# A change to a kernel

A Trainium2 kernel in raw Bass. Each change is traced through the code before it is run; then its result is given, and at the end why.

## The inputs

From the reference program:

~~~python
D_MODEL = 2048
BATCH = 1
SEQ = 256
DEPTH = 1
GRID_W = 64
CTX_LEN = 256
N_MIXERS = 3
N_MOD = 6
MLP_HIDDEN = 4 * D_MODEL
NORM_EPS = 1e-6
FNET_GROUPS = 8
FNET_GROUP_DIM = D_MODEL // FNET_GROUPS
HGRN_EXPAND = 128
HGRN_HEADS = D_MODEL // HGRN_EXPAND
HGRN_DK = HGRN_EXPAND
HGRN_DV = D_MODEL // HGRN_HEADS
HGRN_F = HGRN_HEADS * HGRN_DK
HGRN_CHUNK = 16
DIFF_HEAD_DIM = 128
DIFF_HEADS = D_MODEL // (2 * DIFF_HEAD_DIM)
DIFF_V_DIM = 2 * DIFF_HEAD_DIM
Q_BLOCK = 128
ROPE_BASE = 10000.0
F32 = jnp.float32
HEAD_DIM = 128
D_MIX = D_MODEL
GLA_HEADS = D_MIX // 2 // HEAD_DIM
GLA_DK = HEAD_DIM // 2
GLA_DV = HEAD_DIM
GLA_RANK = 16
GLA_TAU = 16.0
GLA_CHUNK = 64
FOX_HEADS = D_MIX // 4 // HEAD_DIM
FOX_BLOCK = 128
MEM_HEADS = 4
MEM_TOKENS = 256
N_OUT_HEADS = GLA_HEADS + FOX_HEADS + MEM_HEADS
D_FF = 4 * D_MODEL
EPS = 1e-6
_drawn_inputs = setup_inputs
def setup_inputs(seed=0):
    out = dict(first_inputs(seed))
    for name, value in second_inputs(seed + 1).items():
        if name != "x":
            out[name + "_2"] = value
    return out
def setup_inputs(seed=0):
    import zlib
    import numpy as np
    out = dict(_drawn_inputs(seed))
    spreads = {}
    factors = {'b_mod': 3.461,
     'attn_norm_g_2': 3.87,
     'fox_q_norm_g_2': 8.0,
     'fox_k_norm_g_2': 8.0,
     'mem_norm_g_2': 8.0,
     'mem_q_norm_g_2': 8.0,
     'mem_k_norm_g_2': 8.0,
     'out_norm_g_2': 6.7,
     'mlp_norm_g_2': 12.086}
    for name, (base, spread) in spreads.items():
        noise = np.random.default_rng([zlib.crc32(name.encode()), seed]).standard_normal(out[name].shape)
        drawn = base * np.exp(spread * noise) if base else spread * noise
        out[name] = __import__('jax').numpy.asarray(drawn.astype(out[name].dtype))
    for name, factor in factors.items():
        out[name] = (out[name] * factor).astype(out[name].dtype)
    return out
~~~

## The kernel

This version passes the check below. Parts that the changes do not touch are left out, as marked.

~~~python
from contextlib import ExitStack
import concourse.bass as bass
import numpy as np
from concourse import mybir
F32 = mybir.dt.float32
F32R = mybir.dt.float32r
U8 = mybir.dt.uint8
ALU = mybir.AluOpType
ACT = mybir.ActivationFunctionType
AX = mybir.AxisListType
P = 128
D = 2048
S = 256
HALVES = S // P
KT = D // P
FF = 4 * D
GC = 512
CH = 8
RAW = 8
FIRST = 12
QT = FF // D
# ... lines 22 to 27 stand in the diff
G1_QUADS = tuple(n for n in range(32) if n // QUAD not in (1, 7))
SH1_QUADS = tuple(n for n in range(32) if n // QUAD in (2, 6))
SH2_QUADS = tuple(n for n in range(32) if n // QUAD in (1, 2, 4, 5))
# ... lines 31 to 39 left out
VROW = dict(c=0, ng0=16, ng2=32, attn=48, mem=64, mlp=80, out=96, gab=112, fqg=116, fkg=117, mqg=118, mkg=119)
VROWS = 120
def program(nc, x, c, w_mod, b_mod, norm_g, w_mlp_in, w_mlp_out, fnet_w_out, mem, attn_g, w_in, gla_w2, gla_b,
# ... lines 43 to 45 left out
    with ctx:
        sems = {}
        def sem(name):
            if name not in sems:
                sems[name] = ctx.enter_context(nc.semaphore(name))
            return sems[name]
        BASE = 16512
        KB = 1024
        O_WH, O_RAW = 0, 32 * KB
        O_H, O_XT, O_U, O_Y = 80 * KB, 96 * KB, 128 * KB, 160 * KB
# ... lines 56 to 58 left out
        def at(name, shape, dt, offset):
            return nc.alloc_sbuf_tensor_at(name, shape, dt, offset=BASE + offset)
        def const(name, shape, dt, size=4):
            n = int(np.prod(shape[1:])) * size
            t = at(name, shape, dt, const_at[0])
            const_at[0] += (n + 31) // 32 * 32
            assert const_at[0] <= 207 * KB + 800
            return t
        raw = at("raw", [P, FIRST, MODC], F32, O_RAW)
        raw_y = at("raw_y", [P, 4, MODC], F32, O_Y)
        raw_u = at("raw_u", [P, 2, MODC], F32, O_U + 24 * KB)
        wh = at("wh", [P, CH, 2, GC], F32R, O_WH)
        wl = at("wl", [P, FIRST, 2, GC], F32R, O_RAW)
        wl_u = at("wl_u", [P, 2, 2, GC], F32R, O_U + 24 * KB)
        h = at("h", [P, HALVES, D], F32, O_H)
        xt = at("xt", [P, KT, 2, S], F32R, O_XT)
        u = at("u", [P, KT, 2, S], F32R, O_U)
        y = at("y", [P, HALVES, D], F32, O_Y)
        acc = [at(f"acc{i}", [P, D], F32, o) for i, o in enumerate((O_ACC0, O_ACC1))]
        tmp = at("tmp", [P, 4, S], F32, O_TMP)
        slot = at("slot", [P, MODC], F32, O_SLOT)
        xn = at("xn", [P, 2, HALVES, D], F32R, O_U)
        junk = at("junk", [P, D], F32, O_U)
        acc2 = at("acc2", [P, D], F32, O_U + 16 * KB)
        x1t = at("x1t", [P, KT, S], F32, O_U)
# ... lines 84 to 90 stand in the diff
        rbc = at("rbc", [P, S], F32, O_SLOT + 2 * KB)
        zt = at("zt", [P, HALVES, GC], F32, O_RAW + RAW * 4 * KB)
        tok = at("tok", [P, HALVES, GC], F32, O_TMP)
        dfth = at("dfth", [P, 2, 2 * S], F32R, O_TMP)
        dftl = at("dftl", [P, 2, 2 * S], F32R, O_SLOT)
        AU = O_U
        qg, kg, bg, eg, qd, kd, soff = (at(n, [P, 4, S], F32, AU + i * 4 * KB)
                                        for i, n in enumerate(("qg", "kg", "bg", "eg", "qd", "kd", "soff")))
        gat, ffz, fft, fc = (at(n, [64, S], F32, AU + (28 + i) * KB) for i, n in enumerate(("gat", "ffz", "fft", "fc")))
        wsh = at("wsh", [P, KT, 64], F32R, AU + 16 * KB)
        wsl = at("wsl", [P, KT, 64], F32R, AU + 20 * KB)
        pf = at("pf", [P, 8, S], F32, AU + 16 * KB)
        pm = at("pm", [P, 8, S], F32, AU + 24 * KB)
        fq, fk, fv, mq = (at(n, [P, 4, S], F32, O_H + i * 4 * KB) for i, n in enumerate(("fq", "fk", "fv", "mq")))
        pt = at("pt", [P, 4, 2, S], F32, O_H)
        ot = at("ot", [P, 4, HALVES, GC], F32, O_Y)
        sd = at("sd", [P, 16, P], F32, O_Y + 8 * KB)
# ... lines 108 to 110 left out
        w2 = at("w2", [16, GC], F32, O_ACC1 + 4 * KB)
        mk = at("mk", [P, 4, S], F32, O_ACC1)
        mv = at("mv", [P, HALVES, GC], F32, O_ACC1 + 4 * KB)
        mask = at("mask", [P, HALVES, S], F32, O_SLOT)
        fcq = at("fcq", [P, 8], F32, O_SLOT + 3 * KB)
        head_sq = [at(f"head_sq{i}", [P, 8, P], F32, O_RAW + RAW * 4 * KB + i * 8 * KB) for i in range(2)]
        fcb = at("fcb", [P, 4, S], F32, O_RAW + RAW * 4 * KB + 4 * KB)
        bias = at("bias", [P, 8, S], F32, O_RAW + RAW * 4 * KB + 8 * KB)
        ident = const("ident", [P, P], F32)
        ones = const("ones", [P, P], F32)
        vrow = const("vrow", [P, P], F32)
        vt = const("vt", [P, VROWS], F32)
        lmask = const("lmask", [P, 8, P], U8, 1)
# ... lines 124 to 135 stand in the diff
        mk_dram = nc.dram_tensor("mk_spill", [P, 4 * S], F32).ap()
        mv_dram = nc.dram_tensor("mv_spill", [P, HALVES * GC], F32).ap()
        fc_dram = nc.dram_tensor("fc_spill", [4, S], F32).ap()
        h_dram = nc.dram_tensor("h_spill", [P, HALVES * D], F32).ap()
        def rows(w):
            return w.rearrange("(kt p) n -> p kt n", p=P)
        def flat(ap):
            return ap.rearrange("p a b -> p (a b)")
        def v(name, n=1, i=0):
            return vt[:, VROW[name] + i:VROW[name] + i + n]
# ... lines 146 to 150 left out
        C_ML1 = C_SH2 + MODN + HEAD
        G_MEM, G_FN, G_ML1 = 0, 2, 2 + GQ
# ... lines 153 to 158 stand in the diff
                ("chunk", 2), ("tile", 22), ("tile", 23), ("chunk", 3), ("tile", 24), ("chunk", 4), ("tile", 25), ("tile", 26),
                ("chunk", 5), ("tile", 27), ("chunk", 6), ("tile", 28), ("tile", 29), ("tile", 30), ("tile", 31), ("chunk", 7)]
# ... lines 161 to 210 left out
        def row_loads(engine, part):
            vec_rows = [("c", c[0], KT), ("ng0", norm_g[0, 0], KT), ("ng2", norm_g[0, 2], KT), ("attn", attn_g, KT),
# ... lines 213 to 217 left out
            for dst, src in rows_of[part::2]:
                engine.dma_start(dst, src).then_inc(sem(f"rows_in{part}"), 16)
        block = ctx.enter_context(nc.Block())
        @block.sync
        def _(sp):
            def load(cc, view):
                s, use = slot_of(cc)
                before = USES[s][use - 2] if use > 1 else None
                if before in CHUNK_AT:
                    sp.wait_ge(sem("chunk_used"), CHUNK_AT[before] + 1)
# ... lines 228 to 234 stand in the diff
            def raw_slot(s, view):
                return tile_at(s) if len(view.shape) == 2 else tile_at(s).rearrange("p (t n) -> p t n", t=2)
            def mod_view(vec, n):
                kt, half = mod_part(n)
                return w_mod[0, kt * P:(kt + 1) * P, vec * D + half * MODC:vec * D + (half + 1) * MODC]
            def weight(w, i, col):
                return rows(w)[:, 2 * i:2 * i + 2, col:col + GC]
            sp.dma_start(y[:, :, :], mem[0].rearrange("(a p) d -> p a d", p=P)).then_inc(sem("mem_in"), 16)
            row_loads(sp, 1)
            sp.dma_start(h[:, :, :], x[0].rearrange("(a p) d -> p a d", p=P)).then_inc(sem("x_in"), 16)
# ... lines 245 to 272 left out
            def ring_group(m0, view_of, part=range(CH)):
                for i in part:
                    sp.wait_ge(sem("chunk_used"), m0 + (i - RAW + 1))
# ... lines 276 to 301 left out
            def store(g, half=slice(0, HALVES)):
                cols = slice(g * GC, (g + 1) * GC)
                sp.dma_start(out[0].rearrange("(a p) d -> p a d", p=P)[:, half, cols], h[:, half, cols]).then_inc(sem("stored"), 16)
            for g in range(GQ - 1):
                sp.wait_ge(sem("evacuated"), G_ML2 + 2 * QT * GQ - GQ + g + 1)
                store(g)
            sp.wait_ge(sem("half_out"), 2)
            store(GQ - 1, slice(0, 1))
            sp.wait_ge(sem("evacuated"), G_ML2 + 2 * QT * GQ)
            store(GQ - 1, slice(1, HALVES))
            sp.wait_ge(sem("stored"), 16 * (GQ + 1))
        @block.gpsimd
        def _(pool):
            pool.memset(ones[:, :], 1.0).then_inc(sem("const_set"), 1)
            pool.memset(eps[:, :], EPS).then_inc(sem("const_set"), 1)
            def seed(n, a, vec):
# ... lines 318 to 320 left out
                pool.dma_start(t[0:1, :], b_mod[0:1, vec * D:(vec + 1) * D]).then_inc(sem(f"acc{a}_seeded"), 16)
# ... lines 322 to 330 left out
            pool.dma_start(mk_dram, flat(mkt[:, :, :])).then_inc(sem("mk_spilled"), 16)
            pool.wait_ge(sem("evacuated"), 2)
# ... lines 333 to 339 stand in the diff
            seed(5, 2, 3)
            pool.wait_ge(sem("evacuated"), G_ML1)
            seed(6, 0, 5)
            with pool.Fori(0, QT * GQ) as n2:
                for half in range(2):
# ... lines 345 to 348 left out
                    pool.dma_start(slot[:, :], rows(w_mod[0])[:, bass.ds(n2, 1), 5 * D + half * MODC:5 * D + (half + 1) * MODC]
# ... lines 350 to 364 left out
            pool.dma_start(h_dram, flat(h[:, :, :])).then_inc(sem("h_spilled"), 16)
# ... lines 366 to 370 left out
            pool.dma_start(flat(mk[:, :, :]), mk_dram).then_inc(sem("mkv_in"), 16)
            pool.dma_start(flat(mv[:, :, :]), mv_dram).then_inc(sem("mkv_in"), 16)
# ... lines 373 to 381 left out
            pool.dma_start(flat(h[:, :, :]), h_dram).then_inc(sem("h_back"), 16)
        @block.tensor
        def _(pe):
            mm = nc.tensor.matmul
            def T_chunk(G, i, wide, s, split, beside=None, bank=None, at=None):
# ... lines 387 to 389 left out
                def high(t, j):
                    kt = 2 * i + t
                    mm(ps[:, 4 * par + j, :], wh[:, at, t, j * P:(j + 1) * P], flat(xt[:, kt, :, :]), start=kt == 0, stop=kt == KT - 1,
                       skip_group_check=True)
# ... lines 394 to 433 left out
            def transposes(build, src, rounds=range(4), drained=None):
                for half in range(HALVES):
                    pe.wait_ge(sem("dg_ready"), 2 * build + half + 1)
                for r in rounds:
                    if build == 0 and r:
                        pe.wait_ge(sem("xt_ready"), r)
                    elif r >= 2:
                        if drained is None:
# ... lines 442 to 452 left out
            for part in range(2):
                pe.wait_ge(sem(f"rows_in{part}"), 16 * ((N_ROWS + 1 - part) // 2))
# ... lines 455 to 474 left out
            def mod_sum(a, bank, halves=(0, 1), kts=None, end=True):
                for kt in kts or range(8 * halves[0], 8 * halves[-1] + 8):
                    last = mm(ps[:, bank, kt:kt + 1], (acc[0], acc[1], acc2)[a][:, kt * P:(kt + 1) * P], ones[:, 0:1], start=True, stop=True,
                              skip_group_check=True)
                if end:
                    last.then_inc(sem("mod_mm"), 1)
            def keep_busy(n, bank):
                for _ in range(n):
                    mm(ps[:, bank, 0:P], ident[:, :], ident[:, :], start=True, stop=True)
            def tok_bank(g):
                return 4 if g == 7 else 4 + 2 * (g % 2)
            def dft_tokens(g, beside=None):
                if g >= 2:
# ... lines 488 to 498 stand in the diff
                                beside(n)
                last.then_inc(sem("dft_t"), 1)
# ... lines 501 to 535 left out
            for i in range(CH):
# ... lines 537 to 544 left out
                N_chunk(G_MEM + 1, i, xt, False, *early(CH + i), beside={
                    1: sum_pair(0, 7, range(4)), 2: sum_pair(0, 7, range(4, 8)), 5: sum_pair(1, 1, range(4))}.get(i))
                sh1_rows(CH + i)
                if i == 3:
                    pe.wait_ge(sem("mksq_ready"), 1)
                    pe.wait_ge(sem("tok_out"), 7)
# ... lines 551 to 570 stand in the diff
            pe.wait_ge(sem("mk_ln"), 1)
# ... lines 572 to 581 stand in the diff
            pe.wait_ge(sem("rows_folded"), 5)
            def gate_rows(k, banks, a=0):
                for n, b in enumerate(banks):
                    last = mm(ps[:, b, :], ones[:, :], acc[a][:, n * GC:(n + 1) * GC], start=True, stop=True)
                last.then_inc(sem("gate_mm"), 1)
# ... lines 587 to 596 stand in the diff
            pe.wait_ge(sem("slot_used"), 2)
            for n in (KT - 1, MODN - 1):
                pe.wait_ge(*mod_used(mod_c(C_FN, n)))
# ... lines 600 to 885 left out
        def _(act):
# ... lines 887 to 894 left out
            def hi(i, landed, used):
# ... lines 896 to 898 left out
                A(flat(wh[:, i, :, :]), tile_at(landed[0]), ACT.Copy).then_inc(sem("w_hi"), 1)
# ... lines 900 to 908 left out
            def root(n):
                act.wait_ge(sem("ssm_ready"), n)
                A(srt[:, :], ssm[:, :], ACT.Sqrt, bias=eps[:, 0:1], scale=1.0 / D).then_inc(sem("rooted"), 1)
# ... lines 912 to 920 left out
            A(vtmp[:, :], v("c", KT), ACT.Exp, scale=-1.0).then_inc(sem("c_exp"), 1)
# ... lines 922 to 935 left out
            A(xn[:, 0, 0, :], h[:, 0, :], ACT.Copy, scale=rstd[:, 0:1]).then_inc(sem("xn_hi"), 1)
            act.wait_ge(sem("consts_in"), 16 * N_CONSTS)
            A(dfth[:, :, :], dft_raw[:, :, :], ACT.Copy).then_inc(sem("dft_hi"), 1)
            A(xn[:, 0, 1, :], h[:, 1, :], ACT.Copy, scale=rstd[:, 1:2]).then_inc(sem("xn_hi"), 1)
            xt_hi(0, v("mem", KT), (1,))
            def tok_out(g):
# ... lines 942 to 948 stand in the diff
                    hi_static(0)
                    hi_static(1)
# ... lines 951 to 958 left out
            A(flat(mksq[:, :, :]).rearrange("p (b n) -> p b n", b=2), ps[:, 0:2, :], ACT.Square).then_inc(sem("mksq_ready"), 1)
            A(flat(mkt[:, :, :]).rearrange("p (b n) -> p b n", b=2), ps[:, 0:2, :], ACT.Copy).then_inc(sem("evacuated"), 1)
            for m in range(CH + 4, 2 * CH):
                hi_static(m)
                if m == 2 * CH - 3:
                    act.wait_ge(sem("mk_mm"), 1)
                    A(flat(mksq[:, :, :]).rearrange("p (b n) -> p b n", b=2), ps[:, 4:6, :], ACT.Ln, bias=eps[:, 0:1],
                      scale=1.0 / P).then_inc(sem("mk_ln"), 1)
                    act.wait_ge(sem("mk_ln"), 1)
                    A(mksq[:, :, :], mksq[:, :, :], ACT.Exp, scale=-0.5).then_inc(sem("mk_root"), 1)
            act.wait_ge(sem("chunk_used"), 2 * CH)
# ... lines 970 to 1001 stand in the diff
            A(tmp[:, 0, 0:1], eps[:, 0:1], ACT.Sqrt)
            for g in range(GQ):
# ... lines 1004 to 1013 left out
            def h_squares(n0, ns=range(4), piece=1):
                for n in ns:
                    a, b = divmod(n, 2)
                    act.wait_ge(sem("h_piece"), n0 + piece * (n + 1))
                    A(flat(tmp[:, :, :]), h[:, a, b * 1024:(b + 1) * 1024], ACT.Square,
# ... lines 1019 to 1023 left out
            for r in range(4):
                act.wait_ge(sem("turned"), 4 + r + 1)
                for j in range(4):
                    kt = 4 * r + j
                    last = A(x1t[:, kt, :], ps[:, 4 + 2 * (r % 2) + j // 2, (j % 2) * S:(j % 2 + 1) * S], ACT.Copy,
                             scale=a2[:, kt:kt + 1])
# ... lines 1030 to 1043 left out
            def out_hi(g):
                def step(j):
                    if j == 1:
                        act.wait_ge(sem("turned"), 12 + g + 1)
                        for n in range(4):
                            kt = 4 * g + n
                            last = A(xt[:, kt, 0, :], ps[:, 6 + n // 2, (n % 2) * S:(n % 2 + 1) * S], ACT.Copy,
                                     scale=v("mlp", 1, kt))
                        last.then_inc(sem("xt_hi"), 1)
                return step
            def mlp_quarter(G0, ups, q, first=None, last=False):
                def up(p, e, between=None):
# ... lines 1056 to 1058 left out
                    A(tmp[:, :, :], ps[:, b0:b0 + 4, S:2 * S], ACT.Copy).then_inc(sem("up_lo"), 1)
                    act.wait_ge(sem("up_sq"), q * 4 + p * 2 + (ups + e + 1))
                    A(u[:, bass.ds(p * 8 + 4 * e, 4), 0, :], tmp[:, :, :], ACT.Copy).then_inc(sem("u_hi"), 1)
                def first_pair():
# ... lines 1063 to 1071 left out
                    A(tmp[:, :, :], ps[:, 0:4, S:2 * S], ACT.Copy).then_inc(sem("up_lo"), 1)
                    act.wait_ge(sem("up_sq"), 1)
                    A(u[:, 0:4, 0, :], tmp[:, :, :], ACT.Copy).then_inc(sem("u_hi"), 1)
# ... lines 1075 to 1078 left out
                    A(flat(tmp[:, :, :]).rearrange("p (b n) -> p b n", b=2), ps[:, 6:8, :], ACT.Copy).then_inc(sem("up_lo"), 1)
                    act.wait_ge(sem("evacuated"), G0 + 2)
                    A(u[:, 4:8, 0, :], tmp[:, :, :], ACT.Copy).then_inc(sem("u_hi"), 1)
# ... lines 1082 to 1116 left out
            def last_squares(a):
# ... lines 1118 to 1121 left out
                A(flat(tmp[:, 0:2, :]), y[:, a, D - GC:], ACT.Square, accum_out=ssq[:, a, 3:4]).then_inc(sem("ysq"), 1)
            def raw_hi(r, js=range(4)):
                act.wait_ge(sem("turned"), 8 + r + 1)
                for j in js:
                    kt = 4 * r + j
                    last = A(xt[:, kt, 0, :], ps[:, RAW_TURN[r] + j // 2, (j % 2) * S:(j % 2 + 1) * S], ACT.Copy,
                             scale=v("attn", 1, kt))
# ... lines 1129 to 1150 left out
            A(wsh[:, :, :], wsr[:, :, :], ACT.Copy).then_inc(sem("ws_hi"), 1)
            def lvl_exp(n):
                act.wait_ge(sem("lvl_d"), n + 1)
                A(eg[:, :, :], eg[:, :, :], ACT.Exp, scale=1.0 / GLA_TAU).then_inc(sem("lvl_e"), 1)
            def head_factor(name, ready, value, bank, scale_of):
# ... lines 1156 to 1168 left out
                A(factor[name][:, :], factor[name][:, :], ACT.Ln, bias=eps[:, 0:1], scale=1.0 / P).then_inc(sem("head_ln"), 1)
                act.wait_ge(sem("head_ln"), n)
                A(factor[name][:, :], factor[name][:, :], ACT.Exp, scale=-0.5).then_inc(sem("head_root"), 1)
# ... lines 1172 to 1176 left out
            def head_in(name, dst, bank, gain):
                act.wait_ge(sem("tok_turn"), HEAD_INS.index(name) + 1)
                A(flat(dst[:, :, :]).rearrange("p (b n) -> p b n", b=2), ps[:, bank:bank + 2, :], ACT.Copy,
                  scale=v(gain)).then_inc(sem("head_in"), 1)
            def gate_hi(n):
                act.wait_ge(sem("gate_turn"), n + 1)
                for j in range(4):
                    last = A(u[:, 4 * n + j, 0, :], ps[:, GATE_BANK[n] + j // 2, (j % 2) * S:(j % 2 + 1) * S], ACT.Copy,
                             scale=v("out", 1, 4 * n + j))
# ... lines 1186 to 1199 left out
            def gate_exp(k):
# ... lines 1201 to 1203 left out
                A(gt[:, :, :], gt[:, :, :], ACT.Exp, scale=-1.0).then_inc(sem("gate_e"), 1)
# ... lines 1205 to 1267 left out
        def _(dve):
            V = nc.vector
            steps = [0]
            def link(ins):
                steps[0] += 1
                ins.then_inc(sem("dve_step"), 1)
                dve.wait_ge(sem("dve_step"), steps[0])
            def lo(i, s, hi_value):
                dve.wait_ge(sem("w_hi"), hi_value)
                V.tensor_tensor(flat(low_at(s)), tile_at(s), flat(wh[:, i, :, :]).bitcast(F32),
                                ALU.subtract).then_inc(sem("w_lo"), 1)
# ... lines 1279 to 1286 left out
            def gemv(vec, c0, n, a):
# ... lines 1288 to 1296 left out
                V.scalar_tensor_tensor(out=t, in0=tile_at(s), scalar=siluc[:, kt:kt + 1], in1=t,
                                       op0=ALU.mult, op1=ALU.add).then_inc(mod_used(mod_c(c0, n))[0], 1)
            folds = [0]
            def fold(vec, c0, half, a, bank):
# ... lines 1301 to 1304 left out
                V.scalar_tensor_tensor(out=t, in0=ps[:, bank:bank + 2, :], scalar=1.0 / QP, in1=t,
                                       op0=ALU.mult, op1=ALU.add).then_inc(sem("rows_folded"), 1)
                folds[0] += 1
                summed[vec, half] = (sem("rows_folded"), folds[0])
            def mean(parts, n, done, value, half=slice(0, HALVES), meanwhile=None):
                dve.wait_ge(sem(done), value)
                V.tensor_reduce(ssm[:, half], ssq[:, half, 0:parts], AX.X, ALU.add).then_inc(sem("ssm_ready"), 1)
# ... lines 1312 to 1338 left out
            V.tensor_tensor(siluc[:, :], v("c", KT), vtmp[:, :], ALU.mult).then_inc(sem("silu_ready"), 1)
            dve.wait_ge(sem("silu_ready"), 1)
            V.tensor_copy(silu32[:, :, :], siluc[:, :].rearrange("p (k o) -> p k o", o=1).to_broadcast([P, KT, QP])).then_inc(sem("silu_ready"), 1)
# ... lines 1342 to 1345 left out
            def normed_lo(a):
                dve.wait_ge(sem("xn_hi"), a + 1)
                V.scalar_tensor_tensor(out=xn[:, 1, a, :], in0=h[:, a, :], scalar=rstd[:, a:a + 1],
                                       in1=xn[:, 0, a, :].bitcast(F32), op0=ALU.mult,
                                       op1=ALU.subtract).then_inc(sem("xn_lo"), 1)
            for n in range(MODN):
                if n == 6:
# ... lines 1353 to 1356 left out
                    V.tensor_tensor(dftl[:, :, :], dft_raw[:, :, :], dfth[:, :, :].bitcast(F32),
                                    ALU.subtract).then_inc(sem("dft_lo"), 1)
# ... lines 1359 to 1367 left out
            for m in range(2 * CH):
# ... lines 1369 to 1378 left out
                if m % CH == CH - 1:
                    fold("sh1", C_MEM, m // CH, 1, 6)
# ... lines 1381 to 1432 stand in the diff
            gemv("g1", C_G1, MODN - 1, 0)
            fold("g1", C_G1, 1, 0, 4)
            dve.wait_ge(sem("acc1_seeded"), 32)
            def gate(k, banks, slot0, halves=(0, 1)):
                dve.wait_ge(sem("gate_mm"), k + 1)
                for half in halves:
                    dve.wait_ge(sem("slot_in"), 16 * (slot0 + half + 1))
                    t = acc[0][:, half * MODC:(half + 1) * MODC].rearrange("p (b n) -> p b n", b=2)
                    V.tensor_tensor(t, ps[:, banks[half]:banks[half] + 2, :],
                                    slot[:, :].rearrange("p (b n) -> p b n", b=2), ALU.mult).then_inc(sem("slot_used"), 1)
                    dve.wait_ge(sem("slot_used"), slot0 + half + 1)
# ... lines 1444 to 1449 left out
            for g in range(GQ):
                G = G_FN + g
                for i in range(CH):
                    if g == 0 and i < AHEAD:
# ... lines 1454 to 1461 stand in the diff
                gemv("sc2", C_FN, n, 1)
            def residual(n):
                a, b = divmod(n, 2)
                cols = slice(b * 1024, (b + 1) * 1024)
                V.scalar_tensor_tensor(out=h[:, a, cols], in0=y[:, a, cols], scalar=rstd[:, a:a + 1],
                                       in1=h[:, a, cols], op0=ALU.mult, op1=ALU.add).then_inc(sem("h_piece"), 1)
            dve.wait_ge(sem("acc2_seeded"), 16)
            def shift_half(half):
                dve.wait_ge(sem("mod_mm"), 4 + half)
                k8 = slice(8 * half, 8 * half + 8)
                V.tensor_copy(s2[:, k8], ps[:, 4 if half else 2, k8]).then_inc(sem("a2_ready"), 1)
# ... lines 1473 to 1490 left out
            V.tensor_tensor(a2[:, :], v("ng2", KT), vtmp[:, :], ALU.mult).then_inc(sem("a2_ready"), 1)
# ... lines 1492 to 1510 left out
            def mlp_quarter(G0, ups, q, side, onto, first=False, last=False):
                def side_chunk(p, e, down):
# ... lines 1513 to 1516 left out
                    V.scalar_tensor_tensor(out=t, in0=slot[:, :], scalar=siluc[:, bass.ds(q * 4 + p + 2 * down, 1)], in1=t,
                                           op0=ALU.mult, op1=ALU.add).then_inc(sem("slot_used"), 1)
                def up(p, e, between=None, squared=1):
# ... lines 1520 to 1524 left out
                    V.tensor_tensor(tmp[:, :, :], ps[:, b0:b0 + 4, 0:S], tmp[:, :, :], ALU.add).then_inc(sem("evacuated"), 1)
# ... lines 1526 to 1530 left out
                    V.tensor_tensor(u[:, w, 1, :], tmp[:, :, :], u[:, w, 0, :].bitcast(F32),
                                    ALU.subtract).then_inc(sem("u_lo"), 1)
                def first_pair():
# ... lines 1534 to 1542 left out
                    V.tensor_tensor(tmp[:, :, :], ps[:, 0:4, 0:S], tmp[:, :, :], ALU.add).then_inc(sem("evacuated"), 1)
# ... lines 1544 to 1547 left out
                    V.tensor_tensor(u[:, 0:4, 1, :], tmp[:, :, :], u[:, 0:4, 0, :].bitcast(F32), ALU.subtract).then_inc(sem("u_lo"), 1)
# ... lines 1549 to 1556 left out
                    V.tensor_tensor(u[:, 4:8, 1, :], tmp[:, :, :], u[:, 4:8, 0, :].bitcast(F32),
                                    ALU.subtract).then_inc(sem("u_lo"), 1)
# ... lines 1559 to 1568 left out
                def down(p, e, tail=False):
# ... lines 1570 to 1589 left out
                    if tail:
                        for a in range(HALVES):
# ... lines 1592 to 1595 left out
                            V.scalar_tensor_tensor(out=onto[:, a, D - GC:], in0=ps[:, b0 + a, :], scalar=rsq[:, a:a + 1],
                                                   in1=onto[:, a, D - GC:], op0=ALU.mult,
                                                   op1=ALU.add).then_inc(sem("evacuated" if a else "half_out"), 1)
                        return
                    dve.wait_ge(sem("chunk_used"), q * 64 + p * 16 + CH * (G0 + 4 + e + 1))
                    cols = bass.ds(p * 1024 + e * GC, GC)
# ... lines 1602 to 1638 left out
            def summed_half(a):
# ... lines 1640 to 1643 left out
                V.tensor_tensor(y[:, a, D - GC:], y[:, a, D - GC:], ps[:, 4 * ((G_WIN - 1) % 2) + a, :],
                                ALU.add).then_inc(sem("evacuated" if a else "half_out"), 1)
            def raw_residual(a, r):
                cols = slice(r * GC, (r + 1) * GC)
# ... lines 1648 to 1739 left out
            def lvl_pre(n):
# ... lines 1741 to 1748 left out
                V.tensor_tensor(ek, ref, b1, ALU.subtract).then_inc(sem("lvl_d"), 1)
# ... lines 1750 to 1779 left out
            V.tensor_scalar(ffz[32:36, :], ffz[32:36, :], foxb[32:36, 0:1], None, ALU.add).then_inc(sem("gat_ready"), 1)
# ... lines 1781 to 1789 left out
            def gate_steps(k):
                n = k - 8
                def step(j):
# ... lines 1793 to 1798 left out
                    if j == (2 if k < 11 else 0):
                        dve.wait_ge(sem("gate_ln"), n + 1)
                        dve.wait_ge(sem("evacuated"), G_WIN + k + 1)
                        V.scalar_tensor_tensor(out=gt[:, :, :], in0=zt[:, :, :], scalar=0.0, in1=gt[:, :, :], op0=ALU.min,
                                               op1=ALU.subtract).then_inc(sem("gate_log"), 1)
# ... lines 1804 to 1811 left out
            def forget_sums(j):
                if j == 4:
# ... lines 1814 to 1822 left out
                    V.tensor_tensor_scan(fc[32:36, P:S], ones[32:36, :], fft[32:36, P:S], fc[32:36, P - 1:P],
                                         ALU.mult, ALU.add).then_inc(sem("fc_ready"), 1)
# ... lines 1825 to 1893 left out
            for g in range(GQ):
# ... lines 1895 to 1899 left out
                cols = slice(g * GC, (g + 1) * GC)
                V.tensor_tensor(h[:, :, cols], h[:, :, cols], ps[:, (0, 2, 0, 4)[g]:(0, 2, 0, 4)[g] + 2, :],
                                ALU.add).then_inc(sem("evacuated"), 1)
# ... lines 1903 to 1910 left out
HEAD_NORMS = ("fq", "fk", "o0", "mq", "o1", "fo", "mo")
HEAD_OUTS = ("o0", "o1", "fo", "mo")
# ... lines 1913 to 1920 stand in the diff
def shape_constants():
    n = np.arange(S)
# ... lines 1923 to 1949 left out
~~~

## The check

Each version is built for the chip and then run in the instruction-level simulator with its race detector on. The run must end, and the outputs must be finite and agree with the reference within bounds. A version can fail by a data race, a semaphore race, a deadlock, NaN or inf, wrong values, a read of memory that it has not written, or a refusal by the build. The simulator fills memory that was never written with NaN and refuses most reads of bytes that still belong to an earlier tile.

## Change 1, to the kernel above

~~~diff
--- before.py
+++ after.py
@@ -22,6 +22,8 @@
 GQ = D // GC
 MODC = 1024
 MODN = KT * D // MODC
+NF = S // 2 + 1
+PAIRS = 4
 QUAD = 4
 QP = P // QUAD
 SC1_QUADS = tuple(n for n in range(32) if n // QUAD not in (3, 7))
@@ -84,7 +86,9 @@
         mkt = at("mkt", [P, 4, S], F32, O_Y)
         mksq = at("mksq", [P, 4, S], F32, O_Y + 4 * KB)
         mvt = at("mvt", [P, HALVES, GC], F32, O_WH + (CH - 1) * 4 * KB)
-        praw = at("praw", [P, 2, HALVES, D], F32, O_U)
+        praw = at("praw", [P, 2, 2, 2 * PAIRS, NF], F32, O_U)
+        fm = at("fm", [P, 2, 4, S], F32, O_U + 24 * KB)
+        fmq = at("fmq", [P, 2, 2, NF - 2], F32, O_U + 20 * KB)
         pdft = at("pdft", [P, 2, 2, 2, 2 * S], F32R, O_Y)
         dft_raw = at("dft_raw", [P, 2, 2 * S], F32, O_ACC1)
         lmask_raw = at("lmask_raw", [P, 8 * P], F32, O_ACC1 + 4 * KB)
@@ -124,12 +128,11 @@
         foxb = const("foxb", [64, 1], F32)
         eps = const("eps", [P, 1], F32)
         silu32 = const("silu32", [P, KT, QP], F32)
-        siluc, a1, na1, s1, a2, s2, vtmp = (const(n, [P, KT], F32)
-                                            for n in ("siluc", "a1", "na1", "s1", "a2", "s2", "vtmp"))
+        siluc, a1, s1, a2, s2, vtmp = (const(n, [P, KT], F32) for n in ("siluc", "a1", "s1", "a2", "s2", "vtmp"))
         ssq = const("ssq", [P, HALVES, 4], F32)
         ssm, srt, rstd, rsq = (const(n, [P, HALVES], F32) for n in ("ssm", "srt", "rstd", "rsq"))
         dg = const("dg", [P, HALVES, P], F32)
-        dc = const("dc", [P, 2], F32)
+        dc = const("dc", [P, 4], F32)
         mx, nmx, sm, rs = (const(n, [P, 8], F32) for n in ("mx", "nmx", "sm", "rs"))
         factor = {n: const("factor_" + n, [P, 8], F32) for n in HEAD_NORMS}
         ps = ctx.enter_context(nc.psum_tensor("ps", [P, 8, 512], F32))
@@ -153,6 +156,16 @@
         G_WIN = G_ML1 + 2 * QT * GQ
         G_WO = G_WIN + 12
         G_ML2 = G_WO + GQ
+        def freqs(t):
+            return t.rearrange("p (c n) -> p c n", c=2)
+        def cos_part(q, dt, z, g):
+            return pdft[:, q % 2, dt, z, g * NF:(g + 1) * NF]
+        def sin_part(q, dt, z, g):
+            return pdft[:, q % 2, dt, z, 2 * NF + g * (NF - 2):2 * NF + (g + 1) * (NF - 2)]
+        def pair_bank(q):
+            return 6 * (q % 2)
+        def even_sums(q, cols):
+            return ps[:, pair_bank(q):pair_bank(q) + 2, 0:2 * NF].rearrange("p d (g n) -> p g d n", g=2)[:, :, :, cols]
         def fn_bank(g):
             return 2 - 2 * (g % 2)
         TAIL = [("chunk", 0), ("tile", 16), ("tile", 17), ("tile", 18), ("tile", 19), ("chunk", 1), ("tile", 20), ("tile", 21),
@@ -228,7 +241,7 @@
                 elif before is not None:
                     sp.wait_ge(*mod_used(before))
                 elif s >= FIRST + 4:
-                    sp.wait_ge(sem("p_lo"), 8)
+                    sp.wait_ge(sem("fm_lo"), PAIRS)
                 elif s >= FIRST:
                     sp.wait_ge(sem("h_piece"), 4)
                 sp.dma_start(raw_slot(s, view), view).then_inc(sem(f"raw_landed{s}"), 16)
@@ -333,7 +346,7 @@
             pool.dma_start(mv_dram, flat(mvt[:, :, :])).then_inc(sem("mv_spilled"), 16)
             pool.wait_ge(sem("p_lo"), 1)
             seed(4, 1, 4)
-            pool.wait_ge(sem("dft_d"), 8)
+            pool.wait_ge(sem("fm_lo"), PAIRS)
             side_gain(0, 1, 0)
             pool.wait_ge(sem("slot_used"), 1)
             side_gain(1, 1, 1)
@@ -488,11 +501,11 @@
                     pe.wait_ge(sem("tok_out"), g if g == 7 else g - 1)
                 n = -1
                 for dt in range(2):
-                    o = ps[:, tok_bank(g) + dt, :]
+                    o = freqs(ps[:, tok_bank(g) + dt, 0:2 * (NF + 1)])
                     d0 = (2 * g + dt) * P
                     for half in range(HALVES):
                         for z, t in ((0, dfth), (0, dftl), (1, dfth)):
-                            last = mm(o, xn[:, z, half, d0:d0 + P], t[:, half, :], start=half == 0 and z == 0 and t is dfth,
+                            last = mm(o, xn[:, z, half, d0:d0 + P], freqs(t[:, half, :])[:, :, 0:NF + 1], start=half == 0 and z == 0 and t is dfth,
                                       stop=half == 1 and z == 1, skip_group_check=True)
                             n += 1
                             if beside and n < KT // 2:
@@ -551,20 +564,20 @@
                     for n in range(2):
                         last = mm(ps[:, 4 + n, :], ones[:, :], flat(mksq[:, 2 * n:2 * n + 2, :]), start=True, stop=True)
                     last.then_inc(sem("mk_mm"), 1)
-            def dft_features(g):
-                pe.wait_ge(sem("p_lo"), g + 1)
-                if g >= 2:
-                    pe.wait_ge(sem("fm_lo"), g - 1)
+            def dft_features(q):
+                pe.wait_ge(sem("p_lo"), q + 1)
+                if q >= 2:
+                    pe.wait_ge(sem("fm_sum"), q - 1)
                 for dq in range(2):
-                    o = ps[:, g % 2, dq * S:(dq + 1) * S]
+                    o = ps[:, pair_bank(q) + dq, :]
                     for kt in range(2):
                         for part in range(2):
                             lhs = slice(part * S + dq * P, part * S + (dq + 1) * P)
-                            mv_ = slice(part * S, (part + 1) * S)
-                            start = dq == 0 and kt == 0 and part == 0
-                            mm(o, dfth[:, kt, lhs], pdft[:, g % 2, kt, 0, mv_], start=start, stop=False, skip_group_check=True)
-                            mm(o, dftl[:, kt, lhs], pdft[:, g % 2, kt, 0, mv_], start=False, stop=False, skip_group_check=True)
-                            last = mm(o, dfth[:, kt, lhs], pdft[:, g % 2, kt, 1, mv_], start=False,
+                            cols = slice(2 * NF, 2 * S) if part else slice(0, 2 * NF)
+                            start = kt == 0 and part == 0
+                            mm(o[:, cols], dfth[:, kt, lhs], pdft[:, q % 2, kt, 0, cols], start=start, stop=False, skip_group_check=True)
+                            mm(o[:, cols], dftl[:, kt, lhs], pdft[:, q % 2, kt, 0, cols], start=False, stop=False, skip_group_check=True)
+                            last = mm(o[:, cols], dfth[:, kt, lhs], pdft[:, q % 2, kt, 1, cols], start=False,
                                       stop=kt == 1 and part == 1, skip_group_check=True)
                 last.then_inc(sem("dft_d"), 1)
             pe.wait_ge(sem("rows_folded"), 4)
@@ -572,10 +585,9 @@
             dft_tokens(7, sum_pair(1, 1, range(4, 8)))
             pe.wait_ge(sem("evacuated"), 2)
             mod_rows("g1", C_G1, 0, 2)
-            for g in range(8):
-                dft_features(g)
-                if g in G1_ROWS_AT:
-                    n = G1_ROWS_AT[g]
+            for q in range(PAIRS):
+                dft_features(q)
+                for n in G1_ROWS_AT[q]:
                     if n == KT:
                         pe.wait_ge(sem("tok_out"), 8)
                     mod_rows("g1", C_G1, n, 2 if n < KT else 4)
@@ -587,10 +599,10 @@
             for g in range(GQ):
                 bank_free(G_FN + g)
                 for i in range(CH):
-                    if g == 0:
-                        pe.wait_ge(sem("fm_lo"), i + 1)
+                    if g == 0 and i % 2 == 0:
+                        pe.wait_ge(sem("fm_lo"), i // 2 + 1)
                     N_chunk(G_FN + g, i, xt, False, *early(CH * (G_FN + g) + i), fn_bank(g))
-                    if (g, i) == (0, 4):
+                    if (g, i) == (0, 6):
                         pe.wait_ge(sem("rows_folded"), 6)
                         pe.wait_ge(sem("mod_out"), 2)
                         gate_rows(0, (4, 5, 6, 7))
@@ -942,7 +954,7 @@
                 act.wait_ge(sem("dft_t"), g + 1)
                 b = 4 if g == 7 else 4 + 2 * (g % 2)
                 for dt in range(2):
-                    last = A(praw[:, dt, :, g * S:(g + 1) * S], ps[:, b + dt, :].rearrange("p (a n) -> p a n", a=2), ACT.Copy)
+                    last = A(praw[:, dt, :, g, :], freqs(ps[:, b + dt, 0:2 * (NF + 1)])[:, :, 0:NF], ACT.Copy)
                 last.then_inc(sem("tok_out"), 1)
             for g in range(6):
                 if g == 5:
@@ -970,32 +982,41 @@
             A(mvt[:, :, :], ps[:, 2:4, :], ACT.Copy).then_inc(sem("evacuated"), 1)
             act.wait_ge(sem("a1_ready"), 1)
             act.wait_ge(sem("tok_out"), 7)
-            def p_hi(g):
-                if g == 7:
+            def p_hi(q):
+                if q == PAIRS - 1:
                     act.wait_ge(sem("tok_out"), 8)
-                if g == 0:
+                if q == 0:
                     act.wait_ge(sem("mk_spilled"), 16)
-                elif g >= 2:
-                    act.wait_ge(sem("dft_d"), g - 1)
-                for dt in range(2):
-                    kt = 2 * g + dt
-                    A(pdft[:, g % 2, dt, 0, 1:S], praw[:, dt, 0, g * S + 1:(g + 1) * S], ACT.Identity, scale=a1[:, kt:kt + 1])
-                    last = A(pdft[:, g % 2, dt, 0, S:2 * S], praw[:, dt, 1, g * S:(g + 1) * S], ACT.Identity, scale=na1[:, kt:kt + 1])
+                elif q >= 2:
+                    act.wait_ge(sem("dft_d"), q - 1)
+                for g in range(2):
+                    for dt in range(2):
+                        kt = 2 * (2 * q + g) + dt
+                        A(cos_part(q, dt, 0, g)[:, 1:NF], praw[:, dt, 0, 2 * q + g, 1:NF], ACT.Identity, scale=a1[:, kt:kt + 1])
+                        last = A(sin_part(q, dt, 0, g), praw[:, dt, 1, 2 * q + g, 1:NF - 1], ACT.Identity, scale=a1[:, kt:kt + 1])
                 last.then_inc(sem("p_hi"), 1)
-            def fm_hi(g):
-                act.wait_ge(sem("dft_d"), g + 1)
-                A(xt[:, 2 * g:2 * g + 2, 0, :], ps[:, g % 2, :].rearrange("p (a b) -> p a b", a=2),
-                  ACT.Copy).then_inc(sem("fm_hi"), 1)
+            def fm_parts(q):
+                act.wait_ge(sem("dft_d"), q + 1)
+                if q >= 2:
+                    act.wait_ge(sem("fm_lo"), q - 1)
+                A(flat(fm[:, q % 2, :, :]).rearrange("p (g d n) -> p g d n", g=2, d=2)[:, :, :, 0:NF:NF - 1], even_sums(q, slice(0, NF, NF - 1)), ACT.Copy)
+                A(fmq[:, :, :, :], ps[:, pair_bank(q):pair_bank(q) + 2, 2 * NF:2 * S].rearrange("p d (g n) -> p g d n", g=2),
+                  ACT.Copy).then_inc(sem("fm_part"), 1)
+            def fm_hi(q):
+                act.wait_ge(sem("fm_sum"), q + 1)
+                A(xt[:, 4 * q:4 * q + 4, 0, :], fm[:, q % 2, :, :], ACT.Copy).then_inc(sem("fm_hi"), 1)
             p_hi(0)
-            for g in range(8):
-                if g < 7:
-                    p_hi(g + 1)
-                if g == 0:
+            p_hi(1)
+            for q in range(PAIRS):
+                if q == 0:
                     tok_out(7)
-                if g == 6:
+                fm_parts(q)
+                if q + 2 < PAIRS:
+                    p_hi(q + 2)
+                if q == PAIRS - 1:
                     hi_static(CH * G_FN)
-                fm_hi(g)
-                if g == 6:
+                fm_hi(q)
+                if q == PAIRS - 1:
                     hi_static(CH * G_FN + 1)
             hi_static(CH * G_FN + 2)
             hi_static(CH * G_FN + 3)
@@ -1381,52 +1402,64 @@
                 if m == 12:
                     mod_vector(1, vtmp[:, :], 7)
                     link(V.tensor_scalar(vtmp[:, :], vtmp[:, :], 1.0, None, ALU.add))
-                    link(V.tensor_tensor(a1[:, :], v("ng0", KT), vtmp[:, :], ALU.mult))
-                    V.tensor_scalar(na1[:, :], a1[:, :], -1.0, None, ALU.mult).then_inc(sem("a1_ready"), 1)
+                    V.tensor_tensor(a1[:, :], v("ng0", KT), vtmp[:, :], ALU.mult).then_inc(sem("a1_ready"), 1)
+                    dve.wait_ge(sem("a1_ready"), 1)
             dve.wait_ge(sem("acc0_seeded"), 32)
-            def p_lo_rest(g):
-                dve.wait_ge(sem("p_hi"), g + 1)
+            def p_lo_rest(q):
+                dve.wait_ge(sem("p_hi"), q + 1)
+                for g in range(2):
+                    for dt in range(2):
+                        kt = 2 * (2 * q + g) + dt
+                        for out_, hi_, in_ in ((cos_part(q, dt, 1, g)[:, 1:NF], cos_part(q, dt, 0, g)[:, 1:NF], praw[:, dt, 0, 2 * q + g, 1:NF]),
+                                               (sin_part(q, dt, 1, g), sin_part(q, dt, 0, g), praw[:, dt, 1, 2 * q + g, 1:NF - 1])):
+                            V.scalar_tensor_tensor(out=out_, in0=in_, scalar=a1[:, kt:kt + 1], in1=hi_.bitcast(F32),
+                                                   op0=ALU.mult, op1=ALU.subtract)
+            def p_lo_first(q):
+                if q:
+                    dve.wait_ge(sem("p_lo"), q)
                 for dt in range(2):
-                    kt = 2 * g + dt
-                    for w, o, n, t in ((0, 1, S, a1), (1, 0, S, na1)):
-                        V.scalar_tensor_tensor(out=pdft[:, g % 2, dt, 1, w * S + o:w * S + n], in0=praw[:, dt, w, g * S + o:g * S + n],
-                                               scalar=t[:, kt:kt + 1], in1=pdft[:, g % 2, dt, 0, w * S + o:w * S + n].bitcast(F32),
-                                               op0=ALU.mult, op1=ALU.subtract)
-            def p_lo_first(g):
-                if g:
-                    dve.wait_ge(sem("p_lo"), g)
-                for dt in range(2):
-                    kt = 2 * g + dt
-                    last = V.tensor_scalar(dc[:, dt:dt + 1], praw[:, dt, 0, g * S:g * S + 1], a1[:, kt:kt + 1],
-                                           s1[:, kt:kt + 1], ALU.mult, ALU.add)
+                    for g in range(2):
+                        kt = 2 * (2 * q + g) + dt
+                        last = V.tensor_scalar(dc[:, 2 * dt + g:2 * dt + g + 1], praw[:, dt, 0, 2 * q + g, 0:1], a1[:, kt:kt + 1],
+                                               s1[:, kt:kt + 1], ALU.mult, ALU.add)
                 link(last)
-                hi0, lo0 = (pdft[:, g % 2, :, z, 0:1].rearrange("p a b -> p (a b)") for z in range(2))
-                link(V.tensor_copy(hi0, dc[:, :]))
-                V.tensor_tensor(lo0, dc[:, :], hi0.bitcast(F32), ALU.subtract).then_inc(sem("p_lo"), 1)
-            def p_lo(g):
-                p_lo_rest(g)
-                p_lo_first(g)
+                hi0, lo0 = (pdft[:, q % 2, :, z, 0:2 * NF].rearrange("p d (g n) -> p d g n", g=2)[:, :, :, 0] for z in range(2))
+                dc0 = dc[:, :].rearrange("p (d g) -> p d g", d=2)
+                link(V.tensor_copy(hi0, dc0))
+                V.tensor_tensor(lo0, dc0, hi0.bitcast(F32), ALU.subtract).then_inc(sem("p_lo"), 1)
             p_lo_rest(0)
+            p_lo_rest(1)
             dve.wait_ge(sem("mod_mm"), 2)
             V.tensor_scalar(s1[:, :], ps[:, 1, 0:KT], float(S), None, ALU.mult).then_inc(sem("mod_out"), 1)
             dve.wait_ge(sem("mod_out"), 2)
             p_lo_first(0)
+            p_lo_first(1)
             gemv("g1", C_G1, 4, 0)
             gemv("g1", C_G1, 5, 0)
-            def fm_lo(g):
-                dve.wait_ge(sem("fm_hi"), g + 1)
-                V.tensor_tensor(xt[:, 2 * g:2 * g + 2, 1, :], ps[:, g % 2, :].rearrange("p (a b) -> p a b", a=2),
-                                xt[:, 2 * g:2 * g + 2, 0, :].bitcast(F32), ALU.subtract).then_inc(sem("fm_lo"), 1)
-            for g in range(8):
-                if g < 7:
-                    p_lo(g + 1)
-                for n in G1_AT[g]:
+            def fm_sum(q):
+                dve.wait_ge(sem("fm_part"), q + 1)
+                if q >= 2:
+                    dve.wait_ge(sem("fm_lo"), q - 1)
+                t = flat(fm[:, q % 2, :, :]).rearrange("p (g d n) -> p g d n", g=2, d=2)
+                V.tensor_tensor(t[:, :, :, 1:NF - 1], even_sums(q, slice(1, NF - 1)), fmq[:, :, :, :], ALU.subtract)
+                V.tensor_tensor(t[:, :, :, S - 1:NF - 1:-1], even_sums(q, slice(1, NF - 1)), fmq[:, :, :, :],
+                                ALU.add).then_inc(sem("fm_sum"), 1)
+            def fm_lo(q):
+                dve.wait_ge(sem("fm_hi"), q + 1)
+                V.tensor_tensor(xt[:, 4 * q:4 * q + 4, 1, :], fm[:, q % 2, :, :], xt[:, 4 * q:4 * q + 4, 0, :].bitcast(F32),
+                                ALU.subtract).then_inc(sem("fm_lo"), 1)
+            for q in range(PAIRS):
+                fm_sum(q)
+                if q + 2 < PAIRS:
+                    p_lo_rest(q + 2)
+                    p_lo_first(q + 2)
+                for n in G1_AT[q]:
                     gemv("g1", C_G1, n, 0)
-                if g == 3:
+                if q == 2:
                     fold("g1", C_G1, 0, 0, 2)
-                if g == 7:
+                if q == PAIRS - 1:
                     lo_static(CH * G_FN)
-                fm_lo(g)
+                fm_lo(q)
             for i in range(1, AHEAD):
                 lo_static(CH * G_FN + i)
                 gemv("g1", C_G1, G1_ALONE + i - 1, 0)
@@ -1454,8 +1487,8 @@
                         continue
                     lo_static(CH * G + i)
                     gemv("sc2", C_FN, CH * g + i - AHEAD, 1)
-                    if (g, i) in ((0, 6), (1, 1)):
-                        gate(0, (4, 6), 0, (g,))
+                    if (g, i) in ((1, 0), (1, 1)):
+                        gate(0, (4, 6), 0, (i,))
                     if g and i == 3:
                         y_block(g - 1)
             for n in range(MODN - AHEAD, MODN):
@@ -1913,8 +1946,8 @@
 HEAD_INS = ("fq", "fk", "mq")
 N_ROWS = 13
 N_CONSTS = 3
-G1_ROWS_AT = {1: 8, 2: 12, 3: 16, 4: 20, 5: 24}
-G1_AT = [(6, 7), (), (), (), (), (), (), ()]
+G1_ROWS_AT = [(), (8,), (12,), (16, 20, 24)]
+G1_AT = [(6, 7), (), (), ()]
 _INS = ["x", "c", "w_mod", "b_mod", "norm_g", "w_mlp_in", "w_mlp_out", "fnet_w_out", "mem_2", "attn_norm_g_2", "w_in_2",
         "gla_a_w2_2", "gla_a_b_2", "fox_f_b_2", "fox_q_norm_g_2", "fox_k_norm_g_2", "mem_norm_g_2", "w_mem_kv_2",
         "mem_q_norm_g_2", "mem_k_norm_g_2", "out_norm_g_2", "w_out_2", "mlp_norm_g_2", "w_up_2", "w_down_2"]
~~~

### Trace

1. Hunks in order.
 - Constants: NF = 129, PAIRS = 4.
 - Buffers: `praw` becomes [P,2,2,8,129] at O_U. `fm` is new at O_U+24K and `fmq` at O_U+20K. `na1` goes, and `dc` becomes [P,4].
 - Helpers: `freqs`, `cos_part`, `sin_part`, `pair_bank` (0 or 6), `even_sums`.
 - Sync: slots from FIRST+4 wait `fm_lo` 4 instead of `p_lo` 8.
 - Pool: side_gain waits `fm_lo` 4 instead of `dft_d` 8.
 - PE: `dft_tokens` writes 2x130 columns. `dft_features` runs per pair, into banks 0,1 or 6,7. The g1 rows are regrouped, the fnet waits use `fm_lo` per pair, and the gate moves to i = 6.
 - ACT: `tok_out` writes `praw[:, dt, :, g, :]`. `p_hi`, `fm_parts` and `fm_hi` run per pair, with new semaphore `fm_part`.
 - DVE: `p_lo_rest`, `p_lo_first`, `fm_sum` (semaphore `fm_sum`), `fm_lo`. The gate halves move to (1,0) and (1,1).
 - Tables: G1_ROWS_AT and G1_AT.

2. Space. `praw` takes 2*2*8*129 = 4128 words = 16512 bytes from O_U. `fmq` is 2032 bytes at O_U+20K, and `fm` is 8192 bytes at O_U+24K, ending at O_U+32K = O_Y. The three do not touch each other. The constants lose `na1` (64 bytes), while `dc` stays inside its 32-byte pad. Nothing overflows.

3. What else lies at O_U? `xn = at("xn", [P, 2, HALVES, D], F32R, O_U)`, 8192 words: word z*4096 + half*2048 + d. `dft_tokens(g)` reads d = 256g..256g+255 of every z and half. The old `praw` [P,2,HALVES,D] had the same geometry, and `tok_out(g)` wrote columns g*S..(g+1)*S. Its output thus fell on exactly the xn columns that `dft_tokens(g)` had just finished with. Does the new layout keep that property?

4. New word of `praw[dt, a, g]`: dt*2064 + a*1032 + g*129, 129 words long. `tok_out(0)` writes 0..128, 1032..1160, 2064..2192 and 3096..3224. The read by `dft_tokens(4)` covers half 0 words 1024..1279 and half 1 words 3072..3327 (z = 0). So 1032..1160 and 3096..3224 are destroyed before group 4 is transformed. The order is fixed: `dft_tokens(4)` waits `tok_out` at 3, so `tok_out(0)` is complete. This pair is ordered, with wrong contents.

5. Is some pair unordered as well? `tok_out(g)` waits only `dft_t` at g+1, and for g below 6 `dft_tokens(g+1)` waits `tok_out` at g, that is, through `tok_out(g-1)`. By these waits `tok_out(g)` and `dft_tokens(g+1)` can overlap in time.
 - g = 0: writes as in step 4. tokens(1) reads 256..511 and 2304..2559. No overlap.
 - g = 3: writes 387..515, 1419..1547, 2451..2579, 3483..3611. tokens(4) reads 1024..1279 and 3072..3327. No overlap.
 - g = 4: writes 516..644, 1548..1676, 2580..2708, 3612..3740. tokens(5) reads 1280..1535 and 3328..3583. No overlap.
 - g = 5: writes 645..773, 1677..1805, 2709..2837, 3741..3869. tokens(6) reads 1536..1791 and 3584..3839. Overlap in 1677..1791 and 3741..3839.

6. Does another wait order `tok_out(5)` against `dft_tokens(6)`? The printed wait for g = 6 is `tok_out` >= 5, satisfied by tok_out(0) to tok_out(4). The banks do not add one: tok_bank(6) is 4, while tok_out(5) reads 6 and 7. The next printed wait, `pe.wait_ge(sem("tok_out"), 7)`, comes at i = 3 of the second memory group and itself needs tokens(6) done. The call site of tokens(6) is among left-out lines, so an extra wait there cannot be excluded. The printed guard does not provide one. Separate engines are ordered only by semaphores, as the Trainium skill's architecture page says. By the printed waits alone, an ACT write against a PE read of the same SBUF words is therefore an unordered pair.

7. Group 7: tokens(7) waits `tok_out` 7, so every earlier tok_out is ordered before it. Its words 1792..2047 and 3840..4095 are partly overwritten by tok_out(5), (6) and others. This is wrong data again, without a race.

8. PSUM in `dft_features`. Each bank gets columns 0..257, then 258..511, with `start` only on kt = 0, part = 0. The start clears the bank's bits, so the first matmul into 258..511 finds them clear and overwrites; later ones add. This fits the PSUM page's idiom for disjoint columns. For q = 2 the PE waits `fm_sum` 1, whose DVE readers follow `fm_part` 1, so both readers of banks 0,1 have finished.

9. `fm` and `fmq` reuse. `fm_parts(1)` rewrites `fmq` without a wait on `fm_sum` 1 inside itself for q < 2. But ACT first runs `fm_hi(0)`, which waits `fm_sum` 1, and that increment sits on the second reader. For q = 2 the `fm_hi(1)` wait does the same. `fm[:, q % 2]` is guarded by `fm_lo` at q-1. Endpoints 0 and 128 come from ACT, 1..127 and 255..129 from DVE, so all 256 columns are written before `fm_hi`.

10. Operands. The DVE reads one PSUM input in `fm_sum`, the other being `fmq` in SBUF; legal. The reversed slice 255..129 gives 127 elements, matching `slice(1, NF - 1)`. Whether the builder takes a negative step is not shown by the code, and the Trainium skill does mention step -1 for VectorE.

11. Deadlock trial. ACT issues p_hi(0), p_hi(1); DVE answers with p_lo 1 and 2; PE's q = 0 gives dft_d 1. fm_parts(0), fm_sum(0), fm_hi(0) and fm_lo(0) follow. p_hi(2) needs dft_d 1, and p_hi(3) needs dft_d 2 and tok_out 8, issued at q = 0. The loads waiting `fm_lo` 4 need dft_features(3), which PE issues before the rows of q = 3. No cycle appears in the printed lines.

12. Weighing. The compact `praw` at O_U no longer falls on the consumed xn columns. The values of groups 4 and later are spoiled on every schedule. By the printed waits, `tok_out(5)` also writes words 1677..1791 while `dft_tokens(6)` may be reading them. The race detector runs during simulation, before outputs are compared, so the forecast is a data race on O_U between ACT and PE. Wrong values are the runner-up, if an unseen wait orders that pair.

Verdict before the run: it fails with a data race (chance of passing: 4 in 100).

### Result

The version read memory that it had not written, or went out of bounds.

~~~text
RuntimeError: Attempt to read data for sbuf tensor xn_63 (id: 20) accessed memory that's potentially conflicting with
  - praw_70 (line 62, 
~~~

## Trying a fix

Step 4 found it: `xn_63` (id 20) is read where `praw_70` now owns bytes, as `tok_out(0)` puts 1032..1160 on group 4's unread columns. The message is cut after "line 62". A repair must keep each group's output within its consumed `xn` columns and below `fmq`.

~~~diff
--- before.py
+++ after.py
@@ -87,5 +87,5 @@
         mksq = at("mksq", [P, 4, S], F32, O_Y + 4 * KB)
         mvt = at("mvt", [P, HALVES, GC], F32, O_WH + (CH - 1) * 4 * KB)
-        praw = at("praw", [P, 2, 2, 2 * PAIRS, NF], F32, O_U)
+        praw = at("praw", [P, 2, 2 * PAIRS, S], F32, O_U)
         fm = at("fm", [P, 2, 4, S], F32, O_U + 24 * KB)
         fmq = at("fmq", [P, 2, 2, NF - 2], F32, O_U + 20 * KB)
@@ -955,5 +955,6 @@
                 b = 4 if g == 7 else 4 + 2 * (g % 2)
                 for dt in range(2):
-                    last = A(praw[:, dt, :, g, :], freqs(ps[:, b + dt, 0:2 * (NF + 1)])[:, :, 0:NF], ACT.Copy)
+                    A(praw[:, dt, g, 0:NF], ps[:, b + dt, 0:NF], ACT.Copy)
+                    last = A(praw[:, dt, g, NF:S], ps[:, b + dt, NF + 2:2 * NF], ACT.Copy)
                 last.then_inc(sem("tok_out"), 1)
             for g in range(6):
@@ -993,6 +994,6 @@
                     for dt in range(2):
                         kt = 2 * (2 * q + g) + dt
-                        A(cos_part(q, dt, 0, g)[:, 1:NF], praw[:, dt, 0, 2 * q + g, 1:NF], ACT.Identity, scale=a1[:, kt:kt + 1])
-                        last = A(sin_part(q, dt, 0, g), praw[:, dt, 1, 2 * q + g, 1:NF - 1], ACT.Identity, scale=a1[:, kt:kt + 1])
+                        A(cos_part(q, dt, 0, g)[:, 1:NF], praw[:, dt, 2 * q + g, 1:NF], ACT.Identity, scale=a1[:, kt:kt + 1])
+                        last = A(sin_part(q, dt, 0, g), praw[:, dt, 2 * q + g, NF:S], ACT.Identity, scale=a1[:, kt:kt + 1])
                 last.then_inc(sem("p_hi"), 1)
             def fm_parts(q):
@@ -1411,6 +1412,6 @@
                     for dt in range(2):
                         kt = 2 * (2 * q + g) + dt
-                        for out_, hi_, in_ in ((cos_part(q, dt, 1, g)[:, 1:NF], cos_part(q, dt, 0, g)[:, 1:NF], praw[:, dt, 0, 2 * q + g, 1:NF]),
-                                               (sin_part(q, dt, 1, g), sin_part(q, dt, 0, g), praw[:, dt, 1, 2 * q + g, 1:NF - 1])):
+                        for out_, hi_, in_ in ((cos_part(q, dt, 1, g)[:, 1:NF], cos_part(q, dt, 0, g)[:, 1:NF], praw[:, dt, 2 * q + g, 1:NF]),
+                                               (sin_part(q, dt, 1, g), sin_part(q, dt, 0, g), praw[:, dt, 2 * q + g, NF:S])):
                             V.scalar_tensor_tensor(out=out_, in0=in_, scalar=a1[:, kt:kt + 1], in1=hi_.bitcast(F32),
                                                    op0=ALU.mult, op1=ALU.subtract)
@@ -1421,5 +1422,5 @@
                     for g in range(2):
                         kt = 2 * (2 * q + g) + dt
-                        last = V.tensor_scalar(dc[:, 2 * dt + g:2 * dt + g + 1], praw[:, dt, 0, 2 * q + g, 0:1], a1[:, kt:kt + 1],
+                        last = V.tensor_scalar(dc[:, 2 * dt + g:2 * dt + g + 1], praw[:, dt, 2 * q + g, 0:1], a1[:, kt:kt + 1],
                                                s1[:, kt:kt + 1], ALU.mult, ALU.add)
                 link(last)
~~~

The 129 cosines and the 127 sines that are used fill exactly 256 words, so `tok_out(g)` writes columns 256g to 256g+255 of the two z = 0 blocks, which `dft_t` has released. `praw` ends at O_U+16K, below `fmq`. The sine source starts at PSUM column 131, frequency 1. Each group costs two more ACT copies, with the increment on the last. The remaining risk is a second fault in the regrouped waits or at an unseen use of `praw`. Chance of passing: 77 in 100.

The patched version passed the check.

The run confirms the cause and the patch together; the patched version was not run on a chip. The patch cures the fault by placement and adds no wait: `praw` now takes 4096 words, against 4128. It gives up the 129-word stride for both parts and the single copy per `dt` in `tok_out`. All hunks follow from the one layout, and no run tested one alone. The "must" in the paragraph before the patch is too strict: a repair need only put each output on words of `xn` that no later read takes, and keep it clear of `fm` and `fmq` while `praw` is still read.

## Why change 1 failed

The printed check decides: the simulator refuses most reads of bytes that another tensor has taken over, this matmul read of `xn` among them, even where the semaphores order the overwrite before the read. Before the change, `praw` had the strides of `xn`, so `tok_out(g)` covered only the columns of group g, which `dft_t` had released.

By the code a chip would be harmed too (not run): the matmuls would take spectra for activations.

The trace in hindsight. Step 4 reached the cause with the right numbers, but closed it as "This pair is ordered, with wrong contents". It took an ordered overwrite to be a matter for the output comparison. `xn` and `praw` are separate `at(...)` tensors, so that read stops the run.

Step 12 then ranked the possible race of `tok_out(5)` with `dft_tokens(6)` above a certain fault two groups earlier. It named wrong values as runner-up, though the refused read comes before any comparison. Step 7 repeats the same slip for group 7. Its "and others" is also false: of the writes before that read, only `tok_out(5)` (1677..1805, 3741..3869) and `tok_out(6)` (1806..1934, 3870..3998) touch words 1792..2047 and 3840..4095.

The race of steps 5 and 6 follows from the printed waits, but was never reported, and a left-out wait could still order the pair. The patched version does not have it: there `tok_out(5)` stays in columns 1280..1535 of each z = 0 half of `xn`, and `dft_tokens(6)` reads 1536..1791.

To carry over. When a buffer that overlays a still-needed tensor gets a new layout, recompute which words each write takes against every later read of the older tensor. In this check, most reads through the older tensor of words overwritten before them are refused, and such a refusal stops the run before any value comparison.
